# A change to a kernel

A Trainium2 kernel in Tile. Each change is traced through the code before it is run; then its result is given, and at the end why.

## The inputs

From the reference program:

~~~python
D_MODEL = 1024
BATCH = 1
SEQ = 1024
DEPTH = 1
GRID_W = 64
CTX_LEN = 256
D_POOL = 1024
POOL_GROUPS = 4
POOL_WINDOWS = (2, 4, 8, 16)
POOL_GW = D_POOL // POOL_GROUPS
D_LRU = 1024
LRU_BLOCKS = 8
LRU_BW = D_LRU // LRU_BLOCKS
LRU_CONV_W = 4
LRU_C = 8.0
D_FF = 3 * D_MODEL
FFN_CONV_W = 3
N_MOD = 6
EPS = 1e-6
D_IN = D_POOL + 2 * D_LRU + 2 * D_MODEL
SPLITS = (D_POOL, D_POOL + D_LRU, D_POOL + 2 * D_LRU, D_POOL + 2 * D_LRU + D_MODEL)
kernel_name = 'hybrid_pool_rglru_convffn_dit_block'
_drawn_inputs = setup_inputs
def setup_inputs(seed: int = 0) -> dict:
    key = jax.random.key(seed)
    ks = jax.random.split(key, 32)
    f32 = jnp.float32
    def nrm(k, shape, scale):
        return jax.random.normal(k, shape, f32) * scale
    p_lam = jax.random.uniform(ks[19], (DEPTH, 2, D_LRU), f32, 0.9, 0.999)
    return {
        'x': nrm(ks[0], (BATCH, SEQ, D_MODEL), 1.0),
        'c': nrm(ks[1], (BATCH, D_MODEL), 1.0),
        'ctx': nrm(ks[2], (BATCH, CTX_LEN, D_MODEL), 1.0),
        'c_ctx': nrm(ks[3], (D_MODEL,), 1.0),
        'w_mod': nrm(ks[4], (DEPTH, D_MODEL, N_MOD * D_MODEL), D_MODEL ** -0.5),
        'b_mod': nrm(ks[5], (DEPTH, N_MOD * D_MODEL), 0.01),
        'g_pre_mix': 1.0 + nrm(ks[6], (DEPTH, D_MODEL), 0.05),
        'g_post_mix': 1.0 + nrm(ks[7], (DEPTH, D_MODEL), 0.05),
        'g_pre_ffn': 1.0 + nrm(ks[8], (DEPTH, D_MODEL), 0.05),
        'g_post_ffn': 1.0 + nrm(ks[9], (DEPTH, D_MODEL), 0.05),
        'w_in': nrm(ks[10], (DEPTH, D_MODEL, D_IN), D_MODEL ** -0.5),
        'pool_w': nrm(ks[11], (DEPTH, POOL_GROUPS, POOL_GW, POOL_GW), POOL_GW ** -0.5),
        'pool_scale': 1.0 + nrm(ks[12], (DEPTH, D_POOL), 0.1),
        'lru_conv_w': nrm(ks[13], (DEPTH, LRU_CONV_W, D_LRU), LRU_CONV_W ** -0.5),
        'lru_conv_b': nrm(ks[14], (DEPTH, D_LRU), 0.01),
        'lru_wa': nrm(ks[15], (DEPTH, 2, LRU_BLOCKS, LRU_BW, LRU_BW), LRU_BW ** -0.5),
        'lru_ba': nrm(ks[16], (DEPTH, 2, D_LRU), 0.01),
        'lru_wx': nrm(ks[17], (DEPTH, 2, LRU_BLOCKS, LRU_BW, LRU_BW), LRU_BW ** -0.5),
        'lru_bx': nrm(ks[18], (DEPTH, 2, D_LRU), 0.01),
        'lru_lambda': jnp.log(p_lam) - jnp.log1p(-p_lam),
        'w_proj_pool': nrm(ks[20], (DEPTH, D_POOL, D_MODEL), D_POOL ** -0.5),
        'w_proj_lru': nrm(ks[21], (DEPTH, D_LRU, D_MODEL), D_LRU ** -0.5),
        'w_out': nrm(ks[22], (DEPTH, D_MODEL, D_MODEL), D_MODEL ** -0.5),
        'w_up': nrm(ks[23], (DEPTH, D_MODEL, 2 * D_FF), D_MODEL ** -0.5),
        'ffn_conv_w': nrm(ks[24], (DEPTH, FFN_CONV_W, FFN_CONV_W, 1, D_FF), 1.0 / FFN_CONV_W),
        'ffn_conv_b': nrm(ks[25], (DEPTH, D_FF), 0.01),
        'w_down': nrm(ks[26], (DEPTH, D_FF, D_MODEL), D_FF ** -0.5),
    }
def setup_inputs(seed=0):
    import zlib
    import numpy as np
    out = dict(_drawn_inputs(seed))
    spreads = {}
    factors = {'ctx': 22.851,
     'b_mod': 3.164,
     'lru_conv_b': 6.088,
     'lru_ba': 64.0,
     'lru_bx': 39.628,
     'ffn_conv_b': 8.0}
    for name, (base, spread) in spreads.items():
        noise = np.random.default_rng([zlib.crc32(name.encode()), seed]).standard_normal(out[name].shape)
        drawn = base * np.exp(spread * noise) if base else spread * noise
        out[name] = __import__('jax').numpy.asarray(drawn.astype(out[name].dtype))
    for name, factor in factors.items():
        out[name] = (out[name] * factor).astype(out[name].dtype)
    return out
~~~

## The kernel

This version passes the check below.

~~~python
from contextlib import ExitStack
import concourse.bass as bass
import concourse.tile as tile
from concourse import mybir
from concourse.masks import make_identity
from concourse._compat import with_exitstack
F32 = mybir.dt.float32
F32R = mybir.dt.float32r
AF = mybir.ActivationFunctionType
ALU = mybir.AluOpType
PSUM = bass.MemoryType.PSUM
D = 1024
SEQ = 1024
CTX = 256
P = 128
KT = 8
ROWS = 16
COLS = 64
NF = 24
NB = 8
WINDOWS = (2, 4, 8, 16)
EPS = 1e-6
SX = SEQ + CTX
_VEC_PARTS = [
    ("b_mod", 16), ("g_pre_mix", 8), ("pool_scale", 8), ("lru_conv_w", 32), ("lru_conv_b", 8),
    ("lru_ba", 16), ("lru_bx", 16), ("lam", 16), ("ffn_conv_w", 216), ("ffn_conv_b", 24), ("cc", 16),
]
VOFF = {}
_o = 0
for _n, _w in _VEC_PARTS:
    VOFF[_n] = _o
    _o += _w
NV = _o
@with_exitstack
def block_kernel(ctx: ExitStack, tc: tile.TileContext, x, cx, vecs, rowv, icnt, w_mod1, w_mod, w_in, pool_w,
                 lru_w, w_pp, w_pl, w_out, w_up, w_down, out):
    nc = tc.nc
    V, A, G, T = nc.vector, nc.scalar, nc.gpsimd, nc.tensor
    cpool = ctx.enter_context(tc.tile_pool(name="cpool", bufs=1))
    gpool = ctx.enter_context(tc.tile_pool(name="gpool", bufs=1))
    small = ctx.enter_context(tc.tile_pool(name="small", bufs=1))
    H = lambda name: gpool.tile([P, 2, KT, 2, 512], F32R, name=name, tag="H")
    vec = cpool.tile([P, NV], F32, name="vec")
    nc.sync.dma_start(vec, vecs)
    def vcol(name, i, n=1):
        return vec[:, VOFF[name] + i:VOFF[name] + i + n]
    ident = cpool.tile([P, P], F32, name="ident")
    make_identity(nc, ident)
    yl_d = tc.dram_tile([KT, P, 2, SEQ], F32, name="yl_d")
    yp_d = tc.dram_tile([KT, P, 2, SEQ], F32, name="yp_d")
    sg_d = tc.dram_tile([KT, P, 2, SEQ], F32, name="sg_d")
    gl_d = tc.dram_tile([KT, P, SEQ], F32, name="gl_d")
    m_d = tc.dram_tile([KT, P, 2, SEQ], F32, name="m_d")
    x1_d = tc.dram_tile([SEQ, D], F32, name="x1_d")
    row_d = tc.dram_tile([4, D], F32, name="row_d")
    nm = [0]
    def uid(s):
        nm[0] += 1
        return f"{s}{nm[0]}"
    def f32(ap):
        return ap.bitcast(F32)
    def split(hi, lo, src):
        A.copy(hi, src)
        V.tensor_sub(lo, src, f32(hi))
    def load_w(src, n=1024, tag="whl", bufs=3, pool=None):
        raw = gpool.tile([P, n], F32, name=uid("raw"), tag="raw", bufs=3)
        nc.sync.dma_start(raw, src)
        w = (pool or gpool).tile([P, 2, n], F32R, name=uid("whl"), tag=tag, bufs=bufs)
        split(w[:, 0, :], w[:, 1, :], raw)
        return w
    def rstd_of(ss, n):
        nb = 3 if n == 1 else 1
        ms = small.tile([P, n], F32, name=uid("ms"), tag=f"ms{n}", bufs=nb)
        V.tensor_scalar(ms, ss, 1.0 / D, EPS, op0=ALU.mult, op1=ALU.add)
        y = small.tile([P, n], F32, name=uid("rs"), tag=f"rs{n}", bufs=nb)
        A.activation(y, ms, AF.Sqrt)
        V.reciprocal(y, y)
        q = small.tile([P, n], F32, name=uid("q"), tag=f"q{n}", bufs=nb)
        V.tensor_mul(q, y, y)
        V.tensor_mul(q, q, ms)
        V.tensor_scalar(q, q, -0.5, 1.5, op0=ALU.mult, op1=ALU.add)
        V.tensor_mul(y, y, q)
        return y
    cs = cpool.tile([P, KT, 2], F32, name="cs")
    ccv = vcol("cc", 0, 16).rearrange("p (k s) -> p k s", s=2)
    S1 = cpool.tile([P, KT, 2], F32, name="S1")
    B1 = cpool.tile([P, KT, 2], F32, name="B1")
    n4 = cpool.tile([P, 16], F32, name="n4")
    p4 = cpool.tile([P, 16], F32, name="p4")
    n8 = cpool.tile([P, 16], F32, name="n8")
    hba = vcol("lru_ba", 0, 32)
    def normed_rows(src, tok_tile, dst, junk, pt_tile, n_tok):
        tiles = []
        ss = small.tile([P, n_tok], F32, name=uid("ss"), tag=f"ss{n_tok}")
        for j in range(n_tok):
            xs = tok_tile()
            nc.sync.dma_start(xs, src[j * P:(j + 1) * P, :])
            A.activation(junk(), xs.rearrange("p (a b) -> p a b", b=512), AF.Square, accum_out=ss[:, j:j + 1])
            tiles.append(xs)
        r = rstd_of(ss, n_tok)
        for j, xs in enumerate(tiles):
            V.tensor_scalar(xs, xs, r[:, j:j + 1], None, op0=ALU.mult)
            for a in range(2):
                pt = pt_tile()
                for k in range(4):
                    T.transpose(pt[:, k, :], xs[:, (4 * a + k) * P:(4 * a + k + 1) * P], ident)
                cp = A.copy if a == 0 else V.tensor_copy
                cp(dst[:, 4 * a:4 * a + 4, j * P:(j + 1) * P], pt)
    def modulate(dst_hi, dst_lo, src, k, which):
        A.activation(dst_hi, src, AF.Identity, scale=S1[:, k, which:which + 1], bias=B1[:, k, which:which + 1])
        G.tensor_scalar(src, src, S1[:, k, which:which + 1], B1[:, k, which:which + 1],
                        op0=ALU.mult, op1=ALU.add)
        V.tensor_sub(dst_lo, src, f32(dst_hi))
    hx = H("hx")
    zctx = tc.tile_pool(name="zc", bufs=1, reuse_waits="tile")
    zc = zctx.__enter__()
    hc = [zc.tile([P, KT, CTX], F32R, name=f"hc{i}", tag=f"hc{i}") for i in range(2)]
    p1ctx = tc.tile_pool(name="z1p", bufs=3, space=PSUM, reuse_waits="tile")
    pp = p1ctx.__enter__()
    pt_tile = lambda: pp.tile([P, 4, P], F32, name=uid("pt"), tag="py", bufs=2)
    with tc.tile_pool(name="z0", bufs=1, reuse_waits="tile") as zp:
        sg = small.tile([P, 16], F32, name="sgc", tag="t16")
        A.activation(sg, vcol("cc", 0, 16), AF.Sigmoid)
        V.tensor_mul(cs, ccv, sg.rearrange("p (k s) -> p k s", s=2))
        csr = zp.tile([P, 2, KT, 2], F32R, name="csr", tag="csr")
        split(csr[:, 0], csr[:, 1], cs)
        xT = [zp.tile([P, KT, 512], F32, name=f"xT{h}", tag=f"xT{h}") for h in range(2)]
        w4 = lambda: zp.tile([P, 1024], F32, name=uid("w4"), tag="w4", bufs=7)
        junk = lambda: hx[:, 1, 0:2, 0, :]
        bm = vcol("b_mod", 0, 16)
        pre = []
        def mod_block(j):
            mt = pp.tile([P, 512], F32, name=uid("mt"), tag="py", bufs=2)
            for a in range(2):
                wm = w4()
                nc.sync.dma_start(wm, w_mod1[j, a])
                wmr = zp.tile([P, 2, 1024], F32R, name=uid("wmr"), tag="wmr", bufs=3)
                split(wmr[:, 0, :], wmr[:, 1, :], wm)
                for kk in range(4):
                    for i, (ci, wi) in enumerate(((0, 0), (0, 1), (1, 0))):
                        T.matmul(mt[0:2, 0:256], csr[:, ci, 4 * a + kk, :], wmr[:, wi, kk * 256:(kk + 1) * 256],
                                 start=(a == 0 and kk == 0 and i == 0), stop=(a == 1 and kk == 3 and i == 2))
            msb = zp.tile([2, 256], F32, name=uid("msb"), tag="msb", bufs=2)
            V.tensor_copy(msb, mt[0:2, 0:256])
            for a in range(2):
                T.transpose(mt[:, 256 + 2 * a:258 + 2 * a], msb[:, a * P:(a + 1) * P], ident[0:2, 0:2])
            V.tensor_scalar(B1[:, j, :], mt[:, 256:258], bm[:, j:j + 1], None, op0=ALU.add)
            V.tensor_scalar(S1[:, j, :], mt[:, 258:260], bm[:, 8 + j:9 + j], 1.0, op0=ALU.add, op1=ALU.add)
            V.tensor_scalar(S1[:, j, :], S1[:, j, :], vcol("g_pre_mix", j), None, op0=ALU.mult)
        def mod_x(h, k):
            modulate(hx[:, h, k, 0, :], hx[:, h, k, 1, :], xT[h][:, k, :], k, 0)
        X0, XJ, WJ = 2, 7, 2
        for j in range(KT):
            if j == X0:
                normed_rows(x[0:512, :], w4, xT[0], junk, pt_tile, 4)
                for k in range(j):
                    mod_x(0, k)
            if j == XJ:
                normed_rows(x[512:1024, :], w4, xT[1], junk, pt_tile, 4)
                for k in range(j):
                    mod_x(1, k)
            mod_block(j)
            if j >= X0:
                mod_x(0, j)
            if j >= XJ:
                mod_x(1, j)
            if j == WJ:
                pre = [load_w(w_in[u]) for u in (6, 22, 30)]
    def unit_mm(ps, w, act, n_act=2, extra=None, half_outer=False):
        wv = w.rearrange("p h (k c) -> p h k c", c=P)
        if half_outer:
            for h in range(n_act):
                for k in range(KT):
                    for i, (wi, ai) in enumerate(((0, 0), (0, 1), (1, 0))):
                        T.matmul(ps[:, h * 512:(h + 1) * 512], wv[:, wi, k, :], act(h, k, ai),
                                 start=(k == 0 and i == 0), stop=(k == KT - 1 and i == 2))
            return
        for k in range(KT):
            for i, (wi, ai) in enumerate(((0, 0), (0, 1), (1, 0))):
                st, sp = (k == 0 and i == 0), (k == KT - 1 and i == 2)
                for h in range(n_act):
                    T.matmul(ps[:, h * 512:(h + 1) * 512], wv[:, wi, k, :], act(h, k, ai), start=st, stop=sp)
                if extra is not None:
                    T.matmul(extra[0], wv[:, wi, k, :], extra[1](k, ai), start=st, stop=sp)
    hx_act = lambda h, k, i: hx[:, h, k, i, :]
    ones = cpool.tile([P, P], F32, name="ones")
    G.memset(ones, 1.0)
    def mod_steps(zp, pp, rng, nbuf):
        def row(i):
            t = gpool.tile([1, D], F32, name=uid("rowb"), tag="raw", bufs=3)
            nc.sync.dma_start(t, rowv[i:i + 1, :])
            return t
        for j in rng:
            acc = zp.tile([P, D], F32, name=uid("acc"), tag="acc", bufs=1)
            for k in range(KT):
                raw = gpool.tile([P, D], F32, name=uid("rawm"), tag="raw", bufs=3)
                nc.sync.dma_start(raw, w_mod[k * P:(k + 1) * P, j * D:(j + 1) * D])
                if k == 0:
                    V.tensor_scalar(acc, raw, cs[:, k, 0:1], None, op0=ALU.mult)
                else:
                    V.scalar_tensor_tensor(acc, raw, cs[:, k, 0:1], acc, op0=ALU.mult, op1=ALU.add)
                yield
            ps = pp.tile([P, SEQ], F32, name=uid("pm"), tag="pu", bufs=nbuf)
            for h in range(2):
                T.matmul(ps[:, h * 512:(h + 1) * 512], ones, acc[:, h * 512:(h + 1) * 512],
                         start=True, stop=True)
            o = acc[0:1, :]
            V.tensor_add(o, ps[0:1, :], row(j))
            if j == 0:
                V.tensor_mul(o, o, row(4))
            elif j == 2:
                V.scalar_tensor_tensor(o, o, 1.0, row(5), op0=ALU.add, op1=ALU.mult)
            elif j == 3:
                V.tensor_mul(o, o, row(6))
            G.dma_start(row_d[j:j + 1, :], o)
            yield
    def some(gen, n):
        for _ in range(n):
            next(gen, None)
    with tc.tile_pool(name="z1", bufs=1, reuse_waits="tile") as zp:
        n_unit = [0]
        mods = mod_steps(zp, pp, (0, 1), 3)
        wload = lambda u: pre.pop(0) if pre else load_w(w_in[u])
        def gate_unit(which, c):
            w = wload(24 + 8 * which + c)
            ps = pp.tile([P, SEQ], F32, name=uid("pg"), tag="pu")
            unit_mm(ps, w, hx_act)
            s = zp.tile([P, SEQ], F32, name=uid("sg"), tag="sg", bufs=2)
            A.activation(s, ps, AF.Tanh, scale=0.5)
            G.dma_start(sg_d[c, :, which, :], s)
        for g in (3, 2, 1, 0):
            w = WINDOWS[g]
            inv = None
            ds = []
            for ci in range(2):
                c = 2 * g + ci
                wt = wload(c)
                ps = pp.tile([P, SEQ], F32, name=uid("pu"), tag="pu")
                n_unit[0] += 1
                unit_mm(ps, wt, hx_act, half_outer=n_unit[0] <= 2)
                pr = w // 2
                nr = ROWS + w - 1
                up = zp.tile([P, nr, COLS], F32, name=uid("up"), tag="up", bufs=2)
                G.memset(up[:, 0:pr, :], 0.0)
                if nr > pr + ROWS:
                    G.memset(up[:, pr + ROWS:nr, :], 0.0)
                A.copy(up[:, pr:pr + ROWS, :], ps.rearrange("p (r w) -> p r w", w=COLS))
                if inv is None:
                    inv = zp.tile([P, SEQ], F32, name=uid("inv"), tag="inv")
                    nc.sync.dma_start(inv, icnt[g:g + 1, :].to_broadcast([P, SEQ]))
                    praw = zp.tile([P, 512], F32, name=uid("praw"), tag="praw")
                    nc.sync.dma_start(praw, pool_w[g])
                    pw = zp.tile([P, 2, 512], F32R, name=uid("pw"), tag="pw", bufs=1)
                    split(pw[:, 0, :], pw[:, 1, :], praw)
                    pw = pw.rearrange("p h (o k c) -> p h o k c", o=2, k=2)
                ncl = COLS + w - 1
                q = zp.tile([P, ROWS, ncl], F32, name=uid("q"), tag="q", bufs=2)
                G.memset(q[:, :, 0:pr], 0.0)
                if ncl > pr + COLS:
                    G.memset(q[:, :, pr + COLS:ncl], 0.0)
                xa = zp.tile([P, 2048], F32, name=uid("xa"), tag="xa", bufs=2)
                cur, n, step = up, nr, 1
                while step < w:
                    n -= step
                    if 2 * step == w:
                        dst = q[:, :, pr:pr + COLS]
                    else:
                        dst = xa[:, 0:n * COLS].rearrange("p (r w) -> p r w", w=COLS)
                    V.tensor_add(dst, cur[:, 0:n, :], cur[:, step:step + n, :])
                    cur, step = dst, 2 * step
                n, step = ncl, 1
                xv = xa[:, 0:SEQ].rearrange("p (r w) -> p r w", w=COLS)
                while step < w:
                    n -= step
                    dst = xv if 2 * step == w else q[:, :, 0:n]
                    V.tensor_add(dst, q[:, :, 0:n], q[:, :, step:step + n])
                    step *= 2
                V.tensor_mul(xa[:, 0:SEQ], xa[:, 0:SEQ], inv)
                V.tensor_sub(xv, xv, up[:, pr:pr + ROWS, :])
                d = zp.tile([P, 2, SEQ], F32R, name=uid("d"), tag="d", bufs=2)
                split(d[:, 0, :], d[:, 1, :], xa[:, 0:SEQ])
                ds.append(d)
                wu = wload(16 + c)
                pu = pp.tile([P, SEQ], F32, name=uid("pu"), tag="pu")
                unit_mm(pu, wu, hx_act, half_outer=n_unit[0] <= 2)
                gl = zp.tile([P, SEQ], F32, name=uid("gl"), tag="sg", bufs=2)
                A.activation(gl, pu, AF.Gelu_apprx_tanh)
                G.dma_start(gl_d[c], gl)
                if g == 3:
                    gate_unit(0, c)
                else:
                    some(mods, 3)
            for o in range(2):
                c = 2 * g + o
                yp = zp.tile([P, 2, SEQ], F32R, name=uid("yp"), tag="yp", bufs=1)
                for h in range(2):
                    hs = slice(h * 512, (h + 1) * 512)
                    ps = pp.tile([P, 512], F32, name=uid("pw"), tag="py", bufs=2)
                    for k in range(2):
                        for i, (wi, ai) in enumerate(((0, 0), (0, 1), (1, 0))):
                            T.matmul(ps, pw[:, wi, o, k, :], ds[k][:, ai, hs],
                                     start=(k == 0 and i == 0), stop=(k == 1 and i == 2))
                    A.activation(yp[:, 0, hs], ps, AF.Copy, scale=vcol("pool_scale", c))
                    V.scalar_tensor_tensor(yp[:, 1, hs], ps, vcol("pool_scale", c), f32(yp[:, 0, hs]),
                                           op0=ALU.mult, op1=ALU.subtract)
                G.dma_start(yp_d[c], f32(yp))
            if g == 3:
                xcT = zp.tile([P, KT, CTX], F32, name="xcT", tag="xa", bufs=2)
                normed_rows(cx, lambda: zp.tile([P, D], F32, name=uid("xs"), tag="sg", bufs=2), xcT,
                            lambda: pp.tile([P, 2, 512], F32, name=uid("jk"), tag="pu"), pt_tile, 2)
                for k in range(KT):
                    modulate(hc[0][:, k, :], hc[1][:, k, :], xcT[:, k, :], k, 1)
    lam = vcol("lam", 0, 16)
    tt = lambda s: small.tile([P, 16], F32, name=uid(s), tag=s, bufs=1)
    e = tt("sp_e")
    V.tensor_scalar(e, lam, -1.0, None, op0=ALU.mult)
    V.tensor_tensor(e, e, lam, op=ALU.min)
    A.activation(e, e, AF.Exp)
    u1 = tt("sp_u")
    V.tensor_scalar(u1, e, 1.0, None, op0=ALU.add)
    l1 = tt("sp_l")
    A.activation(l1, u1, AF.Ln)
    V.tensor_scalar(u1, u1, -1.0, None, op0=ALU.add)
    eq = tt("sp_q")
    V.tensor_scalar(eq, u1, 0.0, None, op0=ALU.is_equal)
    V.tensor_add(u1, u1, eq)
    V.reciprocal(u1, u1)
    V.tensor_mul(l1, l1, u1)
    V.tensor_add(l1, l1, eq)
    V.tensor_mul(l1, l1, e)
    V.tensor_scalar(u1, lam, -1.0, 0.0, op0=ALU.mult, op1=ALU.max)
    V.tensor_add(l1, l1, u1)
    V.tensor_scalar(p4, l1, 4.0, None, op0=ALU.mult)
    V.tensor_scalar(n4, l1, -4.0, None, op0=ALU.mult)
    V.tensor_scalar(n8, l1, -8.0, None, op0=ALU.mult)
    V.tensor_scalar(hba, hba, 0.5, None, op0=ALU.mult)
    p1ctx.__exit__(None, None, None)
    with tc.tile_pool(name="z2", bufs=1, reuse_waits="tile") as zp, \
            tc.tile_pool(name="z2p", bufs=1, space=PSUM, reuse_waits="tile") as pp:
        hc_act = lambda k, i: hc[i][:, k, :]
        def gate_unit(which, c):
            w = load_w(w_in[24 + 8 * which + c])
            ps = pp.tile([P, SEQ], F32, name=uid("pg"), tag="pu", bufs=2)
            unit_mm(ps, w, hx_act)
            s = zp.tile([P, SEQ], F32, name=uid("sg"), tag="sg", bufs=2)
            A.activation(s, ps, AF.Tanh, scale=0.5)
            G.dma_start(sg_d[c, :, which, :], s)
        LC = SEQ
        def lru_in(c):
            xp = zp.tile([P, 2, SX], F32R, name=uid("xp"), tag="xp", bufs=1)
            xc = zp.tile([P, SX], F32, name=uid("xc"), tag="xc", bufs=2)
            wt = load_w(w_in[8 + c])
            wg = load_w(lru_w[c], 512, tag="wg", bufs=1, pool=zp).rearrange("p h (m c) -> p h m c", c=P)
            ps = pp.tile([P, SEQ], F32, name=uid("pu"), tag="pu", bufs=2)
            pc = pp.tile([P, CTX], F32, name=uid("pc"), tag="pcu")
            unit_mm(ps, wt, hx_act, extra=(pc, hc_act))
            cw = lambda j: vcol("lru_conv_w", j * 8 + c)
            for o, n, p in ((0, SEQ, ps), (LC, CTX, pc)):
                A.activation(xc[:, o:o + n], p, AF.Identity, scale=cw(2), bias=vcol("lru_conv_b", c))
                for j, s in ((0, 2), (1, 1)):
                    V.scalar_tensor_tensor(xc[:, o + s:o + n], p[:, 0:n - s], cw(j), xc[:, o + s:o + n],
                                           op0=ALU.mult, op1=ALU.add)
                V.scalar_tensor_tensor(xc[:, o:o + n - 1], p[:, 1:n], cw(3), xc[:, o:o + n - 1],
                                       op0=ALU.mult, op1=ALU.add)
            split(xp[:, 0, :], xp[:, 1, :], xc)
            return xp, xc, wg
        def lru_scan(c, xp, xc, wg):
            th2 = zp.tile([P, 2, SX], F32, name=uid("th"), tag="th", bufs=1)
            rs, is_ = [], []
            for d in range(2):
                for m, boff, tag in ((d, 0, "r"), (2 + d, 16, "i")):
                    alt = c == KT - 1 and m != d
                    pg = pp.tile([P, SEQ], F32, name=uid("pg"), tag="pu" if alt else "pg", bufs=2 if alt else 1)
                    pgc = pp.tile([P, CTX], F32, name=uid("pc"), tag="pcu" if alt else "pc")
                    for i, (wi, ai) in enumerate(((0, 0), (0, 1), (1, 0))):
                        for h in range(2):
                            T.matmul(pg[:, h * 512:(h + 1) * 512], wg[:, wi, m, :],
                                     xp[:, ai, h * 512:(h + 1) * 512], start=(i == 0), stop=(i == 2))
                        T.matmul(pgc, wg[:, wi, m, :], xp[:, ai, LC:SX], start=(i == 0), stop=(i == 2))
                    t = zp.tile([P, SX], F32, name=uid(tag), tag=tag, bufs=3 if tag == "i" else 2)
                    bc = hba[:, boff + d * 8 + c:boff + d * 8 + c + 1]
                    A.activation(t[:, 0:SEQ], pg, AF.Tanh, scale=0.5, bias=bc)
                    A.activation(t[:, LC:SX], pgc, AF.Tanh, scale=0.5, bias=bc)
                    (rs if tag == "r" else is_).append(t)
                r, i_ = rs[d], is_[d]
                cv = lambda t: t[:, d * 8 + c:d * 8 + c + 1]
                V.scalar_tensor_tensor(i_, i_, 1.0, xc, op0=ALU.add, op1=ALU.mult)
                th = th2[:, d, :]
                A.activation(th, r, AF.Tanh, scale=cv(p4), bias=cv(p4))
                A.activation(r, r, AF.Exp, scale=cv(n4), bias=cv(n4))
                a2 = zp.tile([P, SX], F32, name=uid("a2"), tag="a2", bufs=1)
                G.tensor_mul(a2, r, r)
                V.scalar_tensor_tensor(th, a2, 1.0, th, op0=ALU.add, op1=ALU.mult)
            A.activation(th2, th2, AF.Sqrt, scale=0.25)
            for d in range(2):
                r, i_, th = rs[d], is_[d], th2[:, d, :]
                V.tensor_mul(th, th, i_)
                if d == 0:
                    V.tensor_tensor_scan(i_[:, LC:SX], r[:, LC:SX], th[:, LC:SX], 0.0, op0=ALU.mult, op1=ALU.add)
                    V.tensor_tensor_scan(i_[:, 0:SEQ], r[:, 0:SEQ], th[:, 0:SEQ], i_[:, SX - 1:SX],
                                         op0=ALU.mult, op1=ALU.add)
                else:
                    rv = lambda t, a, b: t[:, a:b][:, ::-1]
                    V.tensor_tensor_scan(rv(i_, LC, SX), rv(r, LC, SX), rv(th, LC, SX), 0.0,
                                         op0=ALU.mult, op1=ALU.add)
                    V.tensor_tensor_scan(rv(i_, 0, SEQ), rv(r, 0, SEQ), rv(th, 0, SEQ), i_[:, LC:LC + 1],
                                         op0=ALU.mult, op1=ALU.add)
            gl = zp.tile([P, SEQ], F32, name=uid("gl"), tag="gl", bufs=1)
            nc.sync.dma_start(gl, gl_d[c])
            y = is_[0][:, 0:SEQ]
            V.tensor_add(y, y, is_[1][:, 0:SEQ])
            V.tensor_mul(y, y, gl)
            yl = zp.tile([P, 2, SEQ], F32R, name=uid("yl"), tag="ylp")
            split(yl[:, 0, :], yl[:, 1, :], y)
            G.dma_start(yl_d[c], f32(yl))
        gq = [(0, c) for c in range(6)] + [(1, c) for c in range(KT)]
        mods = mod_steps(zp, pp, (2, 3), 2)
        cur = lru_in(0)
        for c in range(KT):
            some(mods, 3)
            nxt = lru_in(c + 1) if c + 1 < KT else None
            lru_scan(c, *cur)
            cur = nxt
            if len(gq) > 6:
                gate_unit(*gq.pop(0))
    zctx.__exit__(None, None, None)
    pq = ctx.enter_context(tc.tile_pool(name="pq", bufs=1, space=PSUM, reuse_waits="tile"))
    def pbank(tag, shape=None):
        return pq.tile(shape or [P, D], F32, name=uid("p" + tag), tag=tag, bufs=2 if tag == "b" else 1)
    with tc.tile_pool(name="pj", bufs=1, reuse_waits="tile") as zp:
        yps = []
        for c in range(KT):
            t = zp.tile([P, 2, SEQ], F32R, name=uid("yps"), tag="big", bufs=8)
            G.dma_start(t, yp_d[c])
            yps.append(t)
        for j, (which, c) in enumerate(gq):
            w = load_w(w_in[24 + 8 * which + c])
            ps = pbank("bbcdbb"[j])
            unit_mm(ps, w, hx_act)
            s = zp.tile([P, SEQ], F32, name=uid("sg"), tag="mq", bufs=2)
            A.activation(s, ps, AF.Tanh, scale=0.5)
            G.dma_start(sg_d[c, :, which, :], s)
        hy = H("hy")
        for c in range(KT):
            for i in range(2):
                G.dma_start(hy[:, :, c, i, :], yl_d[c, :, i, :].rearrange("p (h t) -> p h t", h=2))
        mps = {}
        def sg_load(which, c):
            s = zp.tile([P, SEQ], F32, name=uid("sgp"), tag="sgp", bufs=5)
            nc.sync.dma_start(s, sg_d[c, :, which, :])
            return s
        def pp_unit(c):
            s = sg_load(0, c)
            w = load_w(w_pp[c])
            ps = pbank("cd"[c % 2])
            unit_mm(ps, w, lambda h, k, i: yps[k][:, i, h * 512:(h + 1) * 512])
            V.scalar_tensor_tensor(s, s, 1.0, ps, op0=ALU.add, op1=ALU.mult)
            mps[c] = s
        def pl_unit(c):
            mp = mps.pop(c)
            s = sg_load(1, c)
            w = load_w(w_pl[c])
            ps = pbank("b")
            unit_mm(ps, w, lambda h, k, i: hy[:, h, k, i, :])
            V.scalar_tensor_tensor(s, s, 1.0, ps, op0=ALU.add, op1=ALU.mult)
            V.tensor_add(s, s, mp)
            mh = zp.tile([P, SEQ], F32R, name=uid("mh"), tag="mq", bufs=2)
            ml = zp.tile([P, SEQ], F32R, name=uid("ml"), tag="mq", bufs=2)
            A.activation(mh, s, AF.Copy, scale=0.5)
            V.scalar_tensor_tensor(ml, s, 0.5, f32(mh), op0=ALU.mult, op1=ALU.subtract)
            G.dma_start(m_d[c, :, 0, :], f32(mh))
            G.dma_start(m_d[c, :, 1, :], f32(ml))
            return mh, ml
        wo = []
        for c in range(4):
            pp_unit(c)
        for c in range(KT):
            m_last = pl_unit(c)
            if c < 4:
                pp_unit(c + 4)
            if c >= 4 and c < 6:
                for k in range(4 * c - 16, 4 * c - 12):
                    wo.append(load_w(w_out[k * P:(k + 1) * P, :], tag="big", bufs=8, pool=zp))
        bcs = []
        for j in range(3):
            t = zp.tile([P, D], F32, name=f"bc{j}", tag=f"bc{j}")
            nc.sync.dma_start(t, row_d[j:j + 1, :].to_broadcast([P, D]))
            bcs.append(t)
        ga1g, B2, S2 = bcs
        h2 = H("h2")
        for t in range(8):
            mh = [zp.tile([P, KT, P], F32R, name=uid("mH"), tag="sgp", bufs=5) for i in range(2)]
            nl = KT - 1 if t < 2 else KT
            for i in range(2):
                G.dma_start(mh[i][:, 0:nl, :], m_d[0:nl, :, i, t * P:(t + 1) * P].rearrange("c p s -> p c s"))
                if t < 2:
                    V.tensor_copy(mh[i][:, nl, :], f32(m_last[i][:, t * P:(t + 1) * P]))
            ps = pbank("b")
            for k in range(KT):
                for i, (ai, wi) in enumerate(((0, 0), (0, 1), (1, 0))):
                    for h in range(2):
                        T.matmul(ps[:, h * 512:(h + 1) * 512], mh[ai][:, k, :], wo[k][:, wi, h * 512:(h + 1) * 512],
                                 start=(k == 0 and i == 0), stop=(k == KT - 1 and i == 2))
            xr = gpool.tile([P, D], F32, name=uid("xr"), tag="raw", bufs=3)
            nc.sync.dma_start(xr, x[t * P:(t + 1) * P, :])
            xo = zp.tile([P, D], F32, name=uid("xo"), tag="mq", bufs=2)
            ss = small.tile([P, 1], F32, name=uid("ss"), tag="ss1", bufs=3)
            A.activation(xo, ps, AF.Square, accum_out=ss)
            r = rstd_of(ss, 1)
            V.scalar_tensor_tensor(xo, ps, r[:, 0:1], ga1g, op0=ALU.mult, op1=ALU.mult)
            V.tensor_add(xr, xr, xo)
            G.dma_start(x1_d[t * P:(t + 1) * P, :], xr)
            ss = small.tile([P, 1], F32, name=uid("ss"), tag="ss1", bufs=3)
            A.activation(xo, xr, AF.Square, accum_out=ss)
            r = rstd_of(ss, 1)
            V.scalar_tensor_tensor(xo, xr, r[:, 0:1], S2, op0=ALU.mult, op1=ALU.mult)
            V.tensor_add(xo, xo, B2)
            pt = pbank("c", [P, KT, P])
            for k in range(KT):
                T.transpose(pt[:, k, :], xo[:, k * P:(k + 1) * P], ident)
            hs_, o = t // 4, (t % 4) * P
            A.copy(h2[:, hs_, :, 0, o:o + P], pt)
            V.tensor_sub(h2[:, hs_, :, 1, o:o + P], pt, f32(h2[:, hs_, :, 0, o:o + P]))
    with tc.tile_pool(name="ff", bufs=1, reuse_waits="tile") as zp:
        facc = [zp.tile([P, D], F32, name=f"facc{t}", tag=f"facc{t}") for t in range(8)]
        gu = {}
        def up_unit(f):
            wgt = load_w(w_up[f])
            pg = pbank("b" if f == 0 else "c")
            wu = load_w(w_up[NF + f])
            pu = pbank("d")
            act = lambda h, k, i: h2[:, h, k, i, :]
            def half(ps, w, h):
                wv = w.rearrange("p h (k c) -> p h k c", c=P)
                for k in range(KT):
                    for i, (wi, ai) in enumerate(((0, 0), (0, 1), (1, 0))):
                        T.matmul(ps[:, h * 512:(h + 1) * 512], wv[:, wi, k, :], act(h, k, ai),
                                 start=(k == 0 and i == 0), stop=(k == KT - 1 and i == 2))
            if f == 0:
                half(pg, wgt, 0)
                half(pu, wu, 0)
                half(pg, wgt, 1)
                half(pu, wu, 1)
            else:
                unit_mm(pg, wgt, act)
                unit_mm(pu, wu, act)
            gc = zp.tile([P, 2, SEQ], F32, name=uid("gc"), tag="gc", bufs=3)
            cw = lambda i, j: vcol("ffn_conv_w", (i * 3 + j) * NF + f)
            A.copy(gc[:, 0, :], pg)
            A.activation(gc[:, 1, :], pg, AF.Identity, scale=cw(1, 1), bias=vcol("ffn_conv_b", f))
            gv = gc[:, 0, :].rearrange("p (r w) -> p r w", w=COLS)
            cv = gc[:, 1, :].rearrange("p (r w) -> p r w", w=COLS)
            for i in range(3):
                for j in range(3):
                    if i == 1 and j == 1:
                        continue
                    dr, dc = i - 1, j - 1
                    r0, r1 = max(0, -dr), ROWS - max(0, dr)
                    c0, c1 = max(0, -dc), COLS - max(0, dc)
                    o = cv[:, r0:r1, c0:c1]
                    V.scalar_tensor_tensor(o, gv[:, r0 + dr:r1 + dr, c0 + dc:c1 + dc], cw(i, j), o,
                                           op0=ALU.mult, op1=ALU.add)
            A.activation(gc[:, 0, :], gc[:, 1, :], AF.Gelu_apprx_tanh)
            V.tensor_mul(gc[:, 1, :], gc[:, 0, :], pu)
            g2 = zp.tile([P, 2, SEQ], F32R, name=uid("gu"), tag="gu", bufs=4)
            split(g2[:, 0, :], g2[:, 1, :], gc[:, 1, :])
            gu[f] = g2
        def down(fs):
            ws = [load_w(w_down[f * P:(f + 1) * P, :], tag="wd", bufs=2, pool=zp) for f in fs]
            first, last = fs[0] == 0, fs[-1] == NF - 1
            ga = None
            if last:
                ga = zp.tile([P, D], F32, name="ga2g", tag="gc", bufs=3)
                nc.sync.dma_start(ga, row_d[3:4, :].to_broadcast([P, D]))
                xrs = []
                for q in range(3):
                    t2 = gpool.tile([P, 2, D], F32, name=uid("xr"), tag="whl", bufs=3)
                    nc.sync.dma_start(t2, x1_d[2 * q * P:2 * (q + 1) * P, :].rearrange("(a p) d -> p a d", p=P))
                    xrs += [t2[:, 0, :], t2[:, 1, :]]
                for t in (6, 7):
                    t1 = gpool.tile([P, D], F32, name=uid("xr"), tag="raw", bufs=3)
                    nc.sync.dma_start(t1, x1_d[t * P:(t + 1) * P, :])
                    xrs.append(t1)
            for t in range(8):
                ps = pbank("b")
                n = 3 * len(fs)
                for q, f in enumerate(fs):
                    for i, (ai, wi) in enumerate(((0, 0), (0, 1), (1, 0))):
                        for h in range(2):
                            T.matmul(ps[:, h * 512:(h + 1) * 512], gu[f][:, ai, t * P:(t + 1) * P],
                                     ws[q][:, wi, h * 512:(h + 1) * 512],
                                     start=(q == 0 and i == 0), stop=(q * 3 + i == n - 1))
                if first:
                    A.copy(facc[t], ps)
                    continue
                V.tensor_add(facc[t], facc[t], ps)
                if last:
                    xr = xrs[t]
                    ss = small.tile([P, 1], F32, name=uid("ss"), tag="ss1", bufs=3)
                    jk = zp.tile([P, D], F32, name=uid("jk"), tag="gc", bufs=3)
                    A.activation(jk, facc[t], AF.Square, accum_out=ss)
                    r = rstd_of(ss, 1)
                    V.scalar_tensor_tensor(facc[t], facc[t], r[:, 0:1], ga, op0=ALU.mult, op1=ALU.mult)
                    (V if t == 7 else G).tensor_add(xr, xr, facc[t])
                    nc.sync.dma_start(out[t * P:(t + 1) * P, :], xr)
        for f in range(NF):
            up_unit(f)
            if f % 2 == 1 and f >= 3:
                down((f - 3, f - 2))
        down((NF - 2, NF - 1))
_ORDER = ["x", "cx", "vecs", "rowv", "icnt", "w_mod1", "w_mod", "w_in", "pool_w", "lru_w", "w_pp", "w_pl",
          "w_out", "w_up", "w_down"]
def _layout(inputs):
    import numpy as np
    a = {k: np.asarray(v) for k, v in inputs.items()}
    def units(w):
        n = w.shape[1] // P
        return np.ascontiguousarray(w.reshape(KT, P, n, P).transpose(2, 1, 0, 3).reshape(n, P, KT * P))
    def cols(v):
        v = v.reshape(-1, P)
        return v.T
    parts = {
        "b_mod": cols(a["b_mod"][0][:2 * D]),
        "g_pre_mix": cols(a["g_pre_mix"][0]),
        "pool_scale": cols(a["pool_scale"][0]),
        "lru_conv_w": cols(a["lru_conv_w"][0]),
        "lru_conv_b": cols(a["lru_conv_b"][0]),
        "lru_ba": cols(a["lru_ba"][0]),
        "lru_bx": cols(a["lru_bx"][0]),
        "lam": cols(a["lru_lambda"][0]),
        "ffn_conv_w": cols(a["ffn_conv_w"][0]),
        "ffn_conv_b": cols(a["ffn_conv_b"][0]),
        "cc": np.stack([a["c"][0].reshape(KT, P), a["c_ctx"].reshape(KT, P)], axis=2).transpose(1, 0, 2).reshape(P, 16),
    }
    vecs = np.ascontiguousarray(np.concatenate([parts[n] for n, _ in _VEC_PARTS], axis=1))
    rowv = np.ascontiguousarray(np.stack(
        [a["b_mod"][0][(2 + j) * D:(3 + j) * D] for j in range(4)]
        + [a["g_post_mix"][0], a["g_pre_ffn"][0], a["g_post_ffn"][0]]))
    icnt = np.zeros((4, SEQ), np.float32)
    for g, w in enumerate(WINDOWS):
        def cnt(n):
            p = np.arange(n)
            return np.clip(p + w - w // 2, 0, n) - np.clip(p - w // 2, 0, n)
        icnt[g] = (1.0 / (cnt(ROWS)[:, None] * cnt(COLS)[None, :])).reshape(-1).astype(np.float32)
    wm1 = np.ascontiguousarray(
        a["w_mod"][0][:, :2 * D].reshape(2, 4, P, 2, KT, P).transpose(4, 0, 2, 1, 3, 5).reshape(KT, 2, P, 1024))
    pw = a["pool_w"][0].reshape(4, 2, P, 2, P).transpose(0, 2, 3, 1, 4).reshape(4, P, 512)
    wa, wx = a["lru_wa"][0], a["lru_wx"][0]
    lw = np.stack([wa[0], wa[1], wx[0], wx[1]], axis=2).reshape(NB, P, 512)
    return {
        "x": np.ascontiguousarray(a["x"][0]), "cx": np.ascontiguousarray(a["ctx"][0]),
        "vecs": vecs, "rowv": rowv, "icnt": icnt,
        "w_mod1": wm1, "w_mod": np.ascontiguousarray(a["w_mod"][0][:, 2 * D:]), "w_in": units(a["w_in"][0]),
        "pool_w": np.ascontiguousarray(pw), "lru_w": np.ascontiguousarray(lw),
        "w_pp": units(a["w_proj_pool"][0]), "w_pl": units(a["w_proj_lru"][0]),
        "w_out": np.ascontiguousarray(a["w_out"][0]), "w_up": units(a["w_up"][0]),
        "w_down": np.ascontiguousarray(a["w_down"][0]),
    }
def kernel(**inputs):
    import numpy as np
    import concourse.bacc as _bacc
    from concourse.bass_utils import run_bass_kernel_spmd as _run
    nc = _bacc.Bacc("TRN2", target_bir_lowering=False, num_devices=1)
    data = _layout(inputs)
    arrays, args = {}, []
    for name in _ORDER:
        arr = data[name]
        arrays[f"in_{name}_dram"] = arr
        args.append(nc.dram_tensor(f"in_{name}_dram", arr.shape, mybir.dt.from_np(arr.dtype), kind="ExternalInput").ap())
    args.append(nc.dram_tensor("out_0_dram", (SEQ, D), F32, kind="ExternalOutput").ap())
    with tile.TileContext(nc) as tc:
        block_kernel(tc, *args)
    r = _run(nc, [arrays], core_ids=[0])
    return np.asarray(r.results[0]["out_0_dram"]).reshape(1, SEQ, D)
~~~

## The check

Each version is built for the chip and then run in the instruction-level simulator with its race detector on. The run must end, and the outputs must be finite and agree with the reference within bounds. A version can fail by a data race, a semaphore race, a deadlock, NaN or inf, wrong values, a read of memory that it has not written, or a refusal by the build. The simulator fills memory that was never written with NaN and refuses most reads of bytes that still belong to an earlier tile. Tile gives a tile its slot at its first write; tiles of one tag take their slots in the order in which the code first writes them, while other ready work may be reordered; a deadlock over slots is found when the kernel is built.

## Change 1, to the kernel above

~~~diff
--- before.py
+++ after.py
@@ -428,6 +428,7 @@
     def pbank(tag, shape=None):
         return pq.tile(shape or [P, D], F32, name=uid("p" + tag), tag=tag, bufs=2 if tag == "b" else 1)
     with tc.tile_pool(name="pj", bufs=1, reuse_waits="tile") as zp:
+        NSG, NMQ = 4, 3
         yps = []
         for c in range(KT):
             t = zp.tile([P, 2, SEQ], F32R, name=uid("yps"), tag="big", bufs=8)
@@ -437,7 +438,7 @@
             w = load_w(w_in[24 + 8 * which + c])
             ps = pbank("bbcdbb"[j])
             unit_mm(ps, w, hx_act)
-            s = zp.tile([P, SEQ], F32, name=uid("sg"), tag="mq", bufs=2)
+            s = zp.tile([P, SEQ], F32, name=uid("sg"), tag="mq", bufs=NMQ)
             A.activation(s, ps, AF.Tanh, scale=0.5)
             G.dma_start(sg_d[c, :, which, :], s)
         hy = H("hy")
@@ -446,7 +447,7 @@
                 G.dma_start(hy[:, :, c, i, :], yl_d[c, :, i, :].rearrange("p (h t) -> p h t", h=2))
         mps = {}
         def sg_load(which, c):
-            s = zp.tile([P, SEQ], F32, name=uid("sgp"), tag="sgp", bufs=5)
+            s = zp.tile([P, SEQ], F32, name=uid("sgp"), tag="sgp", bufs=NSG)
             nc.sync.dma_start(s, sg_d[c, :, which, :])
             return s
         def pp_unit(c):
@@ -464,8 +465,8 @@
             unit_mm(ps, w, lambda h, k, i: hy[:, h, k, i, :])
             V.scalar_tensor_tensor(s, s, 1.0, ps, op0=ALU.add, op1=ALU.mult)
             V.tensor_add(s, s, mp)
-            mh = zp.tile([P, SEQ], F32R, name=uid("mh"), tag="mq", bufs=2)
-            ml = zp.tile([P, SEQ], F32R, name=uid("ml"), tag="mq", bufs=2)
+            mh = zp.tile([P, SEQ], F32R, name=uid("mh"), tag="mq", bufs=NMQ)
+            ml = zp.tile([P, SEQ], F32R, name=uid("ml"), tag="mq", bufs=NMQ)
             A.activation(mh, s, AF.Copy, scale=0.5)
             V.scalar_tensor_tensor(ml, s, 0.5, f32(mh), op0=ALU.mult, op1=ALU.subtract)
             G.dma_start(m_d[c, :, 0, :], f32(mh))
@@ -488,8 +489,17 @@
             bcs.append(t)
         ga1g, B2, S2 = bcs
         h2 = H("h2")
+        xos = []
+        def h2_tile(t, after):
+            pt = pbank("c", [P, KT, P])
+            with tc.issue_after(after.ins):
+                for k in range(KT):
+                    T.transpose(pt[:, k, :], xos[t][:, k * P:(k + 1) * P], ident)
+            hs_, o = t // 4, (t % 4) * P
+            A.copy(h2[:, hs_, :, 0, o:o + P], pt)
+            V.tensor_sub(h2[:, hs_, :, 1, o:o + P], pt, f32(h2[:, hs_, :, 0, o:o + P]))
         for t in range(8):
-            mh = [zp.tile([P, KT, P], F32R, name=uid("mH"), tag="sgp", bufs=5) for i in range(2)]
+            mh = [zp.tile([P, KT, P], F32R, name=uid("mH"), tag="sgp", bufs=NSG) for i in range(2)]
             nl = KT - 1 if t < 2 else KT
             for i in range(2):
                 G.dma_start(mh[i][:, 0:nl, :], m_d[0:nl, :, i, t * P:(t + 1) * P].rearrange("c p s -> p c s"))
@@ -499,11 +509,11 @@
             for k in range(KT):
                 for i, (ai, wi) in enumerate(((0, 0), (0, 1), (1, 0))):
                     for h in range(2):
-                        T.matmul(ps[:, h * 512:(h + 1) * 512], mh[ai][:, k, :], wo[k][:, wi, h * 512:(h + 1) * 512],
+                        mm = T.matmul(ps[:, h * 512:(h + 1) * 512], mh[ai][:, k, :], wo[k][:, wi, h * 512:(h + 1) * 512],
                                  start=(k == 0 and i == 0), stop=(k == KT - 1 and i == 2))
             xr = gpool.tile([P, D], F32, name=uid("xr"), tag="raw", bufs=3)
             nc.sync.dma_start(xr, x[t * P:(t + 1) * P, :])
-            xo = zp.tile([P, D], F32, name=uid("xo"), tag="mq", bufs=2)
+            xo = zp.tile([P, D], F32, name=uid("xo"), tag="mq", bufs=NMQ)
             ss = small.tile([P, 1], F32, name=uid("ss"), tag="ss1", bufs=3)
             A.activation(xo, ps, AF.Square, accum_out=ss)
             r = rstd_of(ss, 1)
@@ -515,35 +525,37 @@
             r = rstd_of(ss, 1)
             V.scalar_tensor_tensor(xo, xr, r[:, 0:1], S2, op0=ALU.mult, op1=ALU.mult)
             V.tensor_add(xo, xo, B2)
-            pt = pbank("c", [P, KT, P])
+            xos.append(xo)
+            if t >= 2:
+                h2_tile(t - 2, mm)
+        h2_tile(6, mm)
+        h2_act = lambda h, k, i: h2[:, h, k, i, :]
+        def half(ps, w, h):
+            wv = w.rearrange("p h (k c) -> p h k c", c=P)
             for k in range(KT):
-                T.transpose(pt[:, k, :], xo[:, k * P:(k + 1) * P], ident)
-            hs_, o = t // 4, (t % 4) * P
-            A.copy(h2[:, hs_, :, 0, o:o + P], pt)
-            V.tensor_sub(h2[:, hs_, :, 1, o:o + P], pt, f32(h2[:, hs_, :, 0, o:o + P]))
+                for i, (wi, ai) in enumerate(((0, 0), (0, 1), (1, 0))):
+                    mm = T.matmul(ps[:, h * 512:(h + 1) * 512], wv[:, wi, k, :], h2_act(h, k, ai),
+                                  start=(k == 0 and i == 0), stop=(k == KT - 1 and i == 2))
+            return mm
+        w0 = [load_w(w_up[0]), load_w(w_up[NF])]
+        ps0 = [pbank("b"), pbank("d")]
+        half(ps0[0], w0[0], 0)
+        h2_tile(7, half(ps0[1], w0[1], 0))
     with tc.tile_pool(name="ff", bufs=1, reuse_waits="tile") as zp:
         facc = [zp.tile([P, D], F32, name=f"facc{t}", tag=f"facc{t}") for t in range(8)]
         gu = {}
         def up_unit(f):
-            wgt = load_w(w_up[f])
-            pg = pbank("b" if f == 0 else "c")
-            wu = load_w(w_up[NF + f])
-            pu = pbank("d")
-            act = lambda h, k, i: h2[:, h, k, i, :]
-            def half(ps, w, h):
-                wv = w.rearrange("p h (k c) -> p h k c", c=P)
-                for k in range(KT):
-                    for i, (wi, ai) in enumerate(((0, 0), (0, 1), (1, 0))):
-                        T.matmul(ps[:, h * 512:(h + 1) * 512], wv[:, wi, k, :], act(h, k, ai),
-                                 start=(k == 0 and i == 0), stop=(k == KT - 1 and i == 2))
             if f == 0:
-                half(pg, wgt, 0)
-                half(pu, wu, 0)
-                half(pg, wgt, 1)
-                half(pu, wu, 1)
+                pg, pu = ps0
+                half(pg, w0[0], 1)
+                half(pu, w0[1], 1)
             else:
-                unit_mm(pg, wgt, act)
-                unit_mm(pu, wu, act)
+                wgt = load_w(w_up[f])
+                pg = pbank("c")
+                wu = load_w(w_up[NF + f])
+                pu = pbank("d")
+                unit_mm(pg, wgt, h2_act)
+                unit_mm(pu, wu, h2_act)
             gc = zp.tile([P, 2, SEQ], F32, name=uid("gc"), tag="gc", bufs=3)
             cw = lambda i, j: vcol("ffn_conv_w", (i * 3 + j) * NF + f)
             A.copy(gc[:, 0, :], pg)
~~~

### Trace

1. The diff, hunk by hunk.
- Hunk 1: adds `NSG, NMQ = 4, 3` in pool `pj`.
- Hunk 2: gate tile `s`, tag "mq": bufs 2 to 3.
- Hunk 3: `sg_load` tile, tag "sgp": bufs 5 to 4.
- Hunk 4: `mh`, `ml` in `pl_unit`, tag "mq": bufs 2 to 3.
- Hunk 5: adds the list `xos` and `h2_tile(t, after)`, with PSUM tag "c", eight transposes under `tc.issue_after`, and writes to `h2`. The `mH` tiles, tag "sgp": bufs 5 to 4.
- Hunk 6: keeps the last matmul as `mm`; `xo`, tag "mq": bufs 2 to 3.
- Hunk 7: the transposes of tile t move two trips later. `h2_tile(6)`, the loads `w0` (tags "raw", "whl"), `ps0` (PSUM "b", "d"), both half-0 units and `h2_tile(7)` now sit at the end of `pj`. `up_unit(0)` does only half 1.

2. Tag "sgp" with 4 slots: the order of first writes. The only uses in the projection part come through `sg_load`:
`for c in range(4): pp_unit(c)`, then `for c in range(KT): m_last = pl_unit(c); if c < 4: pp_unit(c + 4)`.
Write P(c) for the tile of `sg_load(0, c)` and L(c) for the tile of `sg_load(1, c)`. The code order is P0, P1, P2, P3, L0, P4, L1, P5, L2, P6, L3, P7, L4, and so on to L7. The first write of each is `nc.sync.dma_start(s, sg_d[c, :, which, :])`, and tiles of one tag are first written in code order. P0 to P3 therefore take slots 0 to 3, and L0 is the fifth tile.

3. What frees a slot for L0? A slot is released after the last access of its tile. P(c) is kept by `mps[c] = s` and fetched by `mp = mps.pop(c)`. Its last access is `V.tensor_add(s, s, mp)` in `pl_unit(c)`, where `s` is L(c).
- P0 is last read by the add that also reads and writes L0. That add follows `V.scalar_tensor_tensor(s, s, 1.0, ps, ...)` on L0, which follows the DMA into L0. That DMA needs a slot.
- P1 is last read with L1, and L1 is first written after L0 and P4.
- P2 needs L2 and P3 needs L3, both later in the tag order.
All four holders depend on L0 or on a tile behind it. No schedule frees a slot.

4. Does reordering open a way? L0 cannot be written before P0 to P3, because the tag order fixes it fifth. No line copies `mp` out of "sgp", and `V.scalar_tensor_tensor(s, s, 1.0, ps, ...)` in `pp_unit` works in place. The `mH` tiles also give `bufs=NSG`, so no call in the pool names 5 any more. The cycle is: DMA into L0 waits for a release of P0; the release of P0 waits for `tensor_add(L0, L0, P0)`; the add waits for the DMA into L0. This is a deadlock over slots, found at build.

5. Check against the constant of the passing code. With 5 slots, L0 takes slot 4. The add frees P0, and P4 takes that slot. L0 is freed after `A.activation(mh, s, ...)` and the `ml` instruction, and L1 takes it. At that point P1, P2, P3, P4 and L1 are live, which is five. The same count holds for c = 2 and 3 (P3 to P6 and L3), then it falls. The peak is exactly 5, which explains the old constant and leaves 4 one short.

6. SBUF space, in case a refusal comes first. Both "sgp" and "mq" tiles are 4096 bytes per partition: `[P, SEQ]` and `[P, D]` fp32 give 1024 × 4, and `[P, KT, P]` gives 8 × 128 × 4. Before: 5 + 2 = 7 slots, 28,672 bytes. After: 4 + 3 = 7 slots, 28,672 bytes. `w0` uses the existing `gpool` tags. PSUM tags stay "b" (2 × 2 banks), "c" (2) and "d" (2), 8 banks in all. Nothing grows.

7. Tag "mq" with 3 slots in the `t` loop. Gate tiles take six turns and `mh`, `ml` sixteen, which ends with `m_last` holding two slots. `xo0` takes the third. `xo1` needs `m_last[0]` or `m_last[1]` released; their last reads are the DMA to `m_d` and `V.tensor_copy(mh[i][:, nl, :], f32(m_last[i]...))` at t = 1, ahead of `xo1`. `xo2` takes the other. `xo3` needs `xo0`, read by `h2_tile(0, mm)` in trip 2, which waits only on trip 2's matmuls and PSUM "c". `xo7` needs `xo4`, transposed in trip 6. Three are live at most, so this tag holds.

8. `mH` tiles with 4 slots. Two per trip, released by that trip's matmuls; trip t + 2 reuses the slots of trip t. With no long-lived holder left after `pl_unit(7)`, four slots would be enough here.

9. `h2_tile` coverage and order. The loop calls it for t − 2 = 0 to 5, then `h2_tile(6, mm)` and `h2_tile(7, ...)`. All eight column blocks are written: `hs_, o` runs from (0, 0) to (1, 384). The half-0 units read `h2[:, 0, k, ai, :]`, written by tiles 0 to 3 before them. The half-1 units in `up_unit(0)` read tiles 4 to 7, all traced earlier. The `issue_after` edges point to matmuls earlier in the code, so they add no backward wait: `h2_tile(7)` writes half 1 of `h2`, and the matmul it follows reads half 0. `h2` takes the single "H" slot after `hy`, whose last reader is `pl_unit(7)`.

10. PSUM for `ps0`. `ps0[0]` is the ninth "b" tile after the eight of the `t` loop and waits for trip 6's tile, last read by `V.scalar_tensor_tensor(xo, ps, r[:, 0:1], ga1g, ...)`. `ps0[1]` takes "d" after `pp_unit(7)`. Columns 0:512 and 512:1024 are separate 2 KiB banks. The Trainium skill, "PSUM — Partial Sum Buffer", states that the first matmul of a group clears the written-bits only in the bank that holds its output, so `start=` on half 1 leaves half 0 intact. Both tiles come from `pq` and `w0` from `gpool`, which stay open past `pj`. `half`, `h2_act`, `ps0` and `w0` remain in function scope for `up_unit`.

11. Tags "whl" and "raw". `w0` holds two of three "whl" slots until half 1 of `up_unit(0)`; `load_w(w_up[1])` takes the third and `w_up[NF + 1]` waits for `w0[0]`, released earlier in code order. The `raw` tiles of `w0` follow `xr6` and `xr7` and need at most `xr5` and `xr6` released. Both waits resolve.

12. Weighing. Steps 6 to 11 show the new pipeline sound and the space unchanged. Steps 2 to 5 show one fault that is certain on every schedule: four `pp_unit` results fill all four "sgp" slots, and each needs a fifth tile of the tag before it can be released. The build should report a deadlock over slots at the `sg_load(1, 0)` DMA of `pl_unit(0)`, before any simulation runs.

Verdict before the run: it deadlocks (chance of passing: 2 in 100).

### Result

The version deadlocked.

~~~text
DeadlockException: Deadlock detected!
Tile sgp556_4721 (needed by I-4722, InstDMACopy from kernel.py::451) is waiting for a slot of tag 'sgp' of pool 'pj' (bufs=4); all of that tag's slots are held by sgp540_4493, sgp544_4550, sgp548_4607, sgp552_4664.
Tile pb579_4970 (needed by I-4971, InstMatmult from kernel.py::182) is waiting for a slot of tag 'b' of pool 'pq' (bufs=2); all of that tag's slots are held by pb559_4728, pb569_4849.
Tile pc585_5034 (needed by I-5035, InstMatmult from kernel.py::182) is waiting for a slot of tag 'c' of pool 'pq' (bufs=1); all of that tag's slots are held by pc565_4792.
Tile whl594_5152 (needed by I-5153, InstTensorCopy from kernel.py::63) is waiting for a slot of tag 'whl' of pool 'gpool' (bufs=3); all of that tag's slots are held by whl578_4967, whl584_5031, whl588_5088.
Tile raw604_5274 (needed by I-5275, InstDMACopy from kernel.py::67) is waiting for a slot of tag 'raw' of pool 'gpool' (bufs=3); all of that tag's slots are held by raw593_5150, raw597_5207, raw602_5269.
Tile whl603_5271 (needed by I-5272, InstTensorCopy from kernel.py::63) is waiting for a slot of tag 'big' of pool 'pj' (bufs=8); all of that tag's slots are held by yps508_4118, yps509_4120, yps510_4122, yps511_4124, yps512_4126, yps513_4128, yps514_4130, yps515_4132.
If the tiles on a line above must be live at the same time, raise bufs= for their tag or give some of them another tag.
  line 683, in kernel: with tile.TileContext(nc) as tc:
~~~

## Trying a fix

Steps 2 to 4 found it: waiting sgp556_4721 is L0, and holders sgp540_4493, sgp544_4550, sgp548_4607, sgp552_4664 are P0 to P3, with `NSG` 4. The repair must drop one live holder; running `pp_unit` three units ahead does so and keeps step 6's seven slots.

~~~diff
--- before.py
+++ after.py
@@ -474,10 +474,10 @@
             return mh, ml
         wo = []
-        for c in range(4):
+        for c in range(3):
             pp_unit(c)
         for c in range(KT):
             m_last = pl_unit(c)
-            if c < 4:
-                pp_unit(c + 4)
+            if c < 5:
+                pp_unit(c + 3)
             if c >= 4 and c < 6:
                 for k in range(4 * c - 16, 4 * c - 12):
~~~

P0, P1, P2 and L0 fill four slots; the add releases P0 for P3, and L1 follows L0. The peak stays four through L4. All eight `pp_unit` calls still run once, and `pp_unit(7)` still precedes the first `wo` load, so the "big" tiles are released. No space is added. The remaining risk is a fault in the delayed transposes that the deadlock hid; steps 7 to 11 find none. Chance of passing: 90 in 100.

The patched version passed the check.

The patched version passed, so the rewritten order fits four "sgp" slots and the delayed transposes build and run; it was not run on a chip. The patch cures the fault and keeps the change's slot split. It gives up one `pp_unit` of lead before the first `pl_unit`. The count is also four at L5 (P5, P6, P7 and L5) and falls from L6. The try's "must drop one live holder" is too strong: the message also names a higher `bufs=` or another tag. Another tag was not tried here.

## Why change 1 failed

The rule comes from the code: each tile kept by `mps[c] = s` stays live until `V.tensor_add(s, s, mp)`, whose other operand is a later tile of the same tag. With `pp_unit` running n units ahead, the tag needs n + 1 slots. The original kernel has the same loops with n = 4 and was protected by `bufs=5`.

On a chip. The build stops while the instructions are being ordered, so no program exists and nothing reaches a chip.

The trace in hindsight. Steps 2 to 4 decided it, and the build stopped at the DMA that step 12 forecast.

Step 5 has one false claim: "then it falls", said of the count after c = 3. At L3 the live tiles are P3, P4, P5, P6 and L3, which is right, but the count does not fall next: P7 is loaded after `pl_unit(3)`, so L4 also meets five (P4 to P7). It falls from L5.

Steps 7 (`NMQ = 3`), 8 (`NSG = 4`) and 11 were not tested by the first build, which stopped. The patched version keeps those lines and passed, which agrees with them; it tested them together, not one by one. No second fault appeared.

To carry over. When a change lowers `bufs` of a tag, or keeps more of its tiles live, count the most tiles of that tag that are live at one time while a later tile of the same tag is written and whose last access depends on that later tile or on a tile behind it, and compare that count plus one with `bufs`.
